# A change to a kernel

A Trainium2 kernel in Tile. Each change is traced through the code before it is run; then its result is given, and at the end why.

## The inputs

From the reference program:

~~~python
D_MODEL = 1024
BATCH = 1
SEQ = 512
DEPTH = 1
D_CONV = D_MODEL // 2
CONV_WIDTH = 31
GROUP_DIM = 64
N_HEADS = 8
N_KV_HEADS = 2
HEAD_DIM = 64
D_ATTN = N_HEADS * HEAD_DIM
D_KV = N_KV_HEADS * HEAD_DIM
WINDOW = 128
BLOCK = 128
D_IN = 2 * D_CONV + D_ATTN + 2 * D_KV
N_GROUPS = 4
EXPERTS_PER_GROUP = 8
N_EXPERTS = N_GROUPS * EXPERTS_PER_GROUP
TOP_K = 2
D_EXPERT = D_MODEL // 4
ALPHA = (2.0 * DEPTH) ** 0.25
BETA = (8.0 * DEPTH) ** -0.25
EPS = 1e-5
NEG_INF = -1e30
kernel_name = "hymba_conformer_swa_sink_hmoe_deepnorm_adaln"
_drawn_inputs = setup_inputs
def setup_inputs(seed: int = 0) -> dict:
    key = jax.random.key(seed)
    ks = jax.random.split(key, 32)
    L, D = DEPTH, D_MODEL
    nrm = lambda k, shp, s: jax.random.normal(k, shp, jnp.float32) * s
    col_scale = jnp.concatenate([
        jnp.full((2 * D_CONV,), BETA), jnp.ones((D_ATTN + D_KV,)), jnp.full((D_KV,), BETA)])
    return {
        "x": nrm(ks[0], (BATCH, SEQ, D), 1.0),
        "c": nrm(ks[1], (BATCH, D), 1.0),
        "w_ada": nrm(ks[2], (L, D, 6 * D), 0.5 * D ** -0.5),
        "b_ada": nrm(ks[3], (L, 6 * D), 0.02),
        "w_in": nrm(ks[4], (L, D, D_IN), D ** -0.5) * col_scale,
        "b_in": nrm(ks[5], (L, D_IN), 0.02),
        "conv_w": nrm(ks[6], (L, CONV_WIDTH, D_CONV), CONV_WIDTH ** -0.5),
        "conv_b": nrm(ks[7], (L, D_CONV), 0.02),
        "conv_ln_g": 1.0 + nrm(ks[8], (L, D_CONV), 0.02),
        "conv_ln_b": nrm(ks[9], (L, D_CONV), 0.02),
        "conv_out_g": 1.0 + nrm(ks[10], (L, D_CONV), 0.02),
        "sinks": nrm(ks[11], (L, N_HEADS), 0.5),
        "attn_out_g": 1.0 + nrm(ks[12], (L, D_ATTN), 0.02),
        "w_out": nrm(ks[13], (L, D_CONV + D_ATTN, D), (D_CONV + D_ATTN) ** -0.5 * BETA),
        "b_out": nrm(ks[14], (L, D), 0.02),
        "ln1_g": 1.0 + nrm(ks[15], (L, D), 0.02),
        "ln1_b": nrm(ks[16], (L, D), 0.02),
        "w_router_group": nrm(ks[17], (L, D, N_GROUPS), D ** -0.5),
        "b_router_group": nrm(ks[18], (L, N_GROUPS), 0.01),
        "w_router_expert": nrm(ks[19], (L, D, N_EXPERTS), D ** -0.5),
        "b_router_expert": nrm(ks[20], (L, N_EXPERTS), 0.01),
        "w_gate": nrm(ks[21], (L, N_EXPERTS, D, D_EXPERT), D ** -0.5 * BETA),
        "w_up": nrm(ks[22], (L, N_EXPERTS, D, D_EXPERT), D ** -0.5 * BETA),
        "w_down": nrm(ks[23], (L, N_EXPERTS, D_EXPERT, D), D_EXPERT ** -0.5 * BETA),
        "ln2_g": 1.0 + nrm(ks[24], (L, D), 0.02),
        "ln2_b": nrm(ks[25], (L, D), 0.02),
    }
def setup_inputs(seed=0):
    import zlib
    import numpy as np
    out = dict(_drawn_inputs(seed))
    spreads = {}
    factors = {'b_ada': 4.806,
     'b_in': 5.545,
     'conv_b': 7.882,
     'conv_ln_g': 8.0,
     'conv_ln_b': 8.0,
     'conv_out_g': 8.0,
     'sinks': 8.0,
     'attn_out_g': 8.0,
     'b_out': 8.0,
     'ln1_g': 2.848,
     'ln1_b': 2.85,
     'w_router_group': 4.556,
     'b_router_group': 8.0,
     'w_router_expert': 4.519,
     'b_router_expert': 8.0,
     'w_gate': 4.15,
     'w_up': 3.991,
     'w_down': 4.012,
     'ln2_g': 2.859,
     'ln2_b': 2.806}
    for name, (base, spread) in spreads.items():
        noise = np.random.default_rng([zlib.crc32(name.encode()), seed]).standard_normal(out[name].shape)
        drawn = base * np.exp(spread * noise) if base else spread * noise
        out[name] = __import__('jax').numpy.asarray(drawn.astype(out[name].dtype))
    for name, factor in factors.items():
        out[name] = (out[name] * factor).astype(out[name].dtype)
    return out
~~~

## The kernel

This version passes the check below. Parts that the changes do not touch are left out, as marked.

~~~python
from contextlib import ExitStack
import concourse.bass as bass
import concourse.tile as tile
from concourse import mybir
from concourse.masks import make_identity
from concourse._compat import with_exitstack
F32 = mybir.dt.float32
F32R = mybir.dt.float32r
BF = mybir.dt.bfloat16
I32 = mybir.dt.int32
U32 = mybir.dt.uint32
AF = mybir.ActivationFunctionType
# ... lines 13 to 15 left out
P = 128
SEQ = 512
D = 1024
NB = 4
KD = 8
NE = 32
FE = 256
# ... lines 23 to 27 left out
NOSLOT = 4096.0
@with_exitstack
def hymba_block(ctx, tc, x, c, w_ada, b_ada, w_in, b_in, conv_w, conv_b, conv_ln_g, conv_ln_b,
# ... lines 31 to 37 left out
    def pool(name, bufs=1, **kw):
        return ctx.enter_context(tc.tile_pool(name=name, bufs=bufs, **kw))
    cst = pool("cst")
    ringW = pool("ringW", NRW)
    ringS = pool("ringS", NRS)
    dram = pool("dram", space=bass.MemoryType.DRAM)
    ps1 = ExitStack()
    ps = ps1.enter_context(tc.tile_pool(name="ps", bufs=1, space=bass.MemoryType.PSUM))
    mid = ExitStack()
    pm_ = mid.enter_context(tc.tile_pool(name="mid", bufs=1))
# ... lines 48 to 55 left out
    def pstp(name):
        return ps.tile([P, 512], F32, tag="tp", name=name, bufs=2)
    def w4(name, dt=F32):
        return pr.tile([P, D], dt, tag="w4", name=name, bufs=4)
    def k2(name, dt=F32):
        return ph.tile([P, 512], dt, tag="k2", name=name, bufs=3)
    def bcast(ap, n):
        return bass.AP(tensor=ap.tensor, offset=ap.offset, ap=[[0, n]] + [list(a) for a in ap.ap])
    V, S, T, G = nc.vector, nc.scalar, nc.tensor, nc.gpsimd
    class Ring:
        def __init__(self, pl, n):
            self.pl, self.n, self.todo, self.out, self.end = pl, n, [], 0, 0
        def push(self, key, load):
            self.todo.append((key, load))
            self.pump()
        def pump(self):
            while self.todo and self.out < self.end + self.n:
                key, load = self.todo.pop(0)
                ck[key] = self.pl.tile([P, 2048], F32, tag="ck", name="ck_" + "_".join(map(str, key)))
                load(ck[key])
# ... lines 76 to 79 left out
    ck = {}
    RW, RS = Ring(ringW, NRW), Ring(ringS, NRS)
    stc = k2("stc")[0:24, 0:P]
    stg = k2("stg")[0:64, 0:P]
    V.memset(stg, 0.0)
    for i, src in enumerate((c[0], b_ada[0:1024], b_ada[1024:2048])):
        nc.sync.dma_start(stc[8 * i:8 * i + 8, :], src.rearrange("(k p) -> k p", p=P))
    rows = {}
    nrow = [0]
    def stage_rows(key, src, n):
        r = nrow[0]
        rows[key] = r
        nrow[0] += n
        S.dma_start(stg[r:r + n, :], src)
    xacc = cst.tile([P, NB, D], F32, name="xacc")
    for b in range(NB):
        nc.sync.dma_start(xacc[:, b, :], x[b * P:(b + 1) * P, :])
    def load_ada0(a, i):
        def go(t):
            src = w_ada[2 * i * P:2 * (i + 1) * P, 0:2048].rearrange("(kk p) (v h n) -> p kk v h n", kk=2, v=2, h=2)
            tv = t.rearrange("p (kk v n) -> p kk v n", kk=2, v=2)
            for kk in range(2):
                nc.sync.dma_start(tv[:, kk], src[:, kk, :, a, :])
        return go
    def load_in(c0, c1=None):
        def go(t):
            tv = t.rearrange("p (k c) -> p k c", k=KD)
            if c1 is None:
                nc.sync.dma_start(tv, w_in[:, c0:c0 + 256].rearrange("(k p) c -> p k c", p=P))
            else:
                for s, c_ in enumerate((c0, c1)):
# ... lines 111 to 134 left out
    for key, src in (("bq", b_in[0, 1024:1536]), ("ag", attn_out_g[0])):
        r = nrow[0]
        rows[key] = r
        nrow[0] += 4
        sv = src.rearrange("(s j c) -> s j c", s=2, j=4)
        for s in range(2):
            S.dma_start(stg[r:r + 4, s * 64:(s + 1) * 64], sv[s])
    cws = k2("cws")[0:TAPS, :]
    S.dma_start(cws, conv_w[0])
    ident = cst.tile([P, P], F32, name="ident")
    make_identity(nc, ident)
    identb = cst.tile([P, P], BF, name="identb")
    G.tensor_copy(identb, ident)
    sel = cst.tile([P, 2], F32, name="sel")
    V.tensor_add(sel, ident[:, 0:64:32], ident[:, 64:128:32])
# ... lines 150 to 158 left out
    G.affine_select(out=triu, in_=onesb, pattern=[[1, P]], compare_op=ALU.is_gt, fill=0.0,
                    base=0, channel_multiplier=-1)
    maskf = k2("maskf")[:, 0:256]
    V.memset(maskf, 0.0)
    G.affine_select(out=maskf[:, 0:128], in_=maskf[:, 0:128], pattern=[[1, P]],
                    compare_op=ALU.is_gt, fill=BIGN, base=0, channel_multiplier=-1)
    G.affine_select(out=maskf[:, 128:256], in_=maskf[:, 128:256], pattern=[[-1, P]],
                    compare_op=ALU.is_ge, fill=BIGN, base=0, channel_multiplier=1)
    maskb = cst.tile([P, 256], BF, name="maskb")
    G.tensor_copy(maskb, maskf)
    iota1 = cst.tile([P, 512], F32, name="iota1")
    G.iota(iota1, pattern=[[1, 512]], base=1, channel_multiplier=0, allow_small_or_imprecise_dtypes=True)
    iota0 = cst.tile([P, 32], F32, name="iota0")
    G.iota(iota0, pattern=[[1, 32]], base=0, channel_multiplier=0, allow_small_or_imprecise_dtypes=True)
    epst = cst.tile([P, 1], F32, name="epst")
    V.memset(epst, EPS)
    mhalf = cst.tile([P, 1], F32, name="mhalf")
    V.memset(mhalf, -0.5)
# ... lines 177 to 183 stand in the diff
    V.tensor_copy(colc, tp[:, 0:24])
    sil = cst.tile([P, KD], F32, name="sil")
    S.activation(sil, colc[:, 0:KD], AF.Silu)
    crep = cst.tile([P, KD, 32], F32, name="crep")
    V.tensor_copy(crep, sil[:, :, None].to_broadcast([P, KD, 32]))
    bsc1 = cst.tile([P, KD], F32, name="bsc1")
    V.tensor_scalar(bsc1, colc[:, 16:24], 1.0, None, op0=ALU.add)
    tp = pstp("tp_stg")
    T.transpose(tp[:, 0:64], stg, ident[0:64, 0:64])
    col = cst.tile([P, 64], F32, name="col")
    V.tensor_copy(col, tp[:, 0:64])
    def C(key, i=0, n=1):
        r = rows[key] + i
        return col[:, r:r + n]
    cw = cst.tile([P, NB, 32], F32, name="cw")
    tp = pstp("tp_cw")
    for g in range(4):
        T.transpose(tp[:, g * 32:g * 32 + TAPS], cws[:, g * P:(g + 1) * P], ident[:TAPS, :TAPS])
    V.tensor_copy(cw[:, :, 0:TAPS], tp[:, :P].rearrange("p (g t) -> p g t", t=32)[:, :, 0:TAPS])
    xT = ph.tile([P, KD, SEQ], F32, tag="b16", name="xT", bufs=1)
    def x_t(k):
        tp = pstp("tp_x")
        for b in range(NB):
            T.transpose(tp[:, b * P:(b + 1) * P], xacc[:, b, k * P:(k + 1) * P], ident)
        (V.tensor_copy if k % 2 else S.copy)(xT[:, k, :], tp)
    def ada0(acc, a, i):
        t = ck["a0", a, i].rearrange("p (kk v n) -> p kk v n", kk=2, v=2)
        for kk in range(2):
            for v in range(2):
                j = 2 * kk + v
                T.matmul(acc[j * 32:(j + 1) * 32, :], crep[:, 2 * i + kk, :], t[:, kk, v, :], start=i == 0,
                         stop=i == 3, tile_position=(0, j * 32))
# ... lines 216 to 218 left out
    def finish0(acc, a):
        ms = k2("ms0")
        V.tensor_copy(ms, acc)
        pc = pstp("pc0")[:, 0:8]
        for q in range(4):
            T.matmul(pc[:, 2 * q:2 * q + 2], ms[:, q * P:(q + 1) * P], sel, start=True, stop=True)
        pv = pc.rearrange("p (q v) -> p v q", v=2)
        ks = slice(4 * a, 4 * a + 4)
        V.tensor_add(sc1[:, ks], pv[:, 1, :], bsc1[:, ks])
        V.tensor_add(sh1[:, ks], pv[:, 0, :], colc[:, 8 + 4 * a:12 + 4 * a])
    hh = pi.tile([P, KD, SEQ], F32R, name="hh")
    hl = pi.tile([P, KD, SEQ], F32R, name="hl")
    def h_hi(k):
        S.activation(hh[:, k, :], xT[:, k, :], AF.Identity, bias=sh1[:, k:k + 1], scale=sc1[:, k:k + 1])
    def h_lo(k):
        V.tensor_scalar(xT[:, k, :], xT[:, k, :], sc1[:, k:k + 1], sh1[:, k:k + 1], op0=ALU.mult, op1=ALU.add)
        V.tensor_sub(hl[:, k, :], xT[:, k, :], hh[:, k, :].bitcast(F32))
    vp = pm_.tile([P, 4, 30 + SEQ], F32, name="vp")
    V.memset(vp[:, :, 0:30], 0.0)
    kT = pm_.tile([P, SEQ], F32, name="kT")
    vt = pm_.tile([P, NB, P], F32, name="vt")
    units = []
    def src_u(g, half):
        return lambda: [ck["u", g].rearrange("p (k c) -> p k c", k=KD)[:, :, half * P:(half + 1) * P]]
    def src_q(j):
        return lambda: [ck["q", s].rearrange("p (k c) -> p k c", k=KD)[:, :, j * 64:(j + 1) * 64] for s in range(2)]
    def src_kv(half):
        return lambda: [ck["kv",].rearrange("p (k c) -> p k c", k=KD)[:, :, half * P:(half + 1) * P]]
    def split(u, a):
# ... lines 248 to 251 left out
        for i, src in enumerate(srcs):
            cs = slice(i * w, (i + 1) * w)
            S.activation(hi[:, :, cs], src[:, 4 * a:4 * a + 4, :], AF.Copy)
            V.tensor_sub(lo[:, :, cs], src[:, 4 * a:4 * a + 4, :], hi[:, :, cs].bitcast(F32))
        return hi, lo
    def mm(acc, w, a):
        hi, lo = w
        for i, (l, r) in enumerate(((hi, hh), (lo, hh), (hi, hl))):
            for k in range(4):
                T.matmul(acc, l[:, k, :], r[:, 4 * a + k, :], start=a == 0 and i == 0 and k == 0,
                         stop=a == 1 and i == 2 and k == 3)
    vtaps, ptaps = [], []
    def conv_groups(gs):
        yps = {}
        def v(g, j):
            if j == 0:
                V.tensor_scalar(y[:, g, :], vp[:, g, 0:SEQ], cw[:, g, 0:1], C("cb", g), op0=ALU.mult, op1=ALU.add)
            else:
                V.scalar_tensor_tensor(y[:, g, :], vp[:, g, j:j + SEQ], cw[:, g, j:j + 1], y[:, g, :],
                                       op0=ALU.mult, op1=ALU.add)
        def p(g, j):
            if j == 1:
                yps[g] = pm_.tile([P, SEQ], F32, tag="yp", name="yp", bufs=2)
                S.activation(yps[g], vp[:, g, j:j + SEQ], AF.Copy, scale=cw[:, g, j:j + 1])
                return
            t = pm_.tile([P, SEQ], F32, tag="yt", name="yt", bufs=2)
            S.activation(t, vp[:, g, j:j + SEQ], AF.Copy, scale=cw[:, g, j:j + 1])
            G.tensor_tensor(yps[g], yps[g], t, op=ALU.add)
        def m(g):
            G.tensor_tensor(y[:, g, :], y[:, g, :], yps[g], op=ALU.add)
        vs = [0] + list(range(NPT + 1, TAPS))
        vtaps.extend(lambda g=g, j=j: v(g, j) for j in vs for g in gs)
        ptaps.extend(lambda g=g, j=j: p(g, j) for j in range(1, NPT + 1) for g in gs)
        ptaps.extend(lambda g=g: m(g) for g in gs)
    def fill(nv, np_):
        for lst, n in ((vtaps, nv), (ptaps, np_)):
            for _ in range(min(n, len(lst))):
                lst.pop(0)()
    held = {}
    def post_ua(g, acc):
        held[g] = acc
    def post_ub(g, acc):
        sg = pm_.tile([P, 512], F32, tag="sg", name="sg", bufs=2)
        S.activation(sg, acc, AF.Sigmoid, bias=C("bu", 4 + g))
        V.scalar_tensor_tensor(vp[:, g, 30:], held[g], C("bu", g), sg, op0=ALU.add, op1=ALU.mult)
# ... lines 297 to 304 left out
        S.activation(kT, acc, AF.Identity, bias=C("bkv", 0))
    def post_v(acc):
        vT = pm_.tile([P, 512], F32, tag="sg", name="vT", bufs=2)
        S.activation(vT, acc, AF.Identity, bias=C("bkv", 1))
        tp = pstp("tp_v")
        for b in range(NB):
            T.transpose(tp[:, b * P:(b + 1) * P], vT[:, b * P:(b + 1) * P], ident)
        V.tensor_copy(vt.rearrange("p b c -> p (b c)"), tp)
        RW.done()
    for g in range(4):
        units.append((f"u{g}a", src_u(g, 0), lambda a, g=g: post_ua(g, a)))
        units.append((f"u{g}b", src_u(g, 1), lambda a, g=g: post_ub(g, a)))
    for j in range(4):
        units.append((f"q{j}", src_q(j), lambda a, j=j: post_q(j, a)))
    units.append(("k", src_kv(0), post_k))
    units.append(("v", src_kv(1), post_v))
    modd = dram.tile([2, 4, 512], F32, name="modd")
    flat = modd.rearrange("s j n -> s (j n)")
    def later():
        for s in (1, 2):
            acc = psB(f"ada{s}")
            ms = k2(f"ms{s}")
            for j in range(4):
                S.dma_start(ms[j * 32:(j + 1) * 32, :], bcast(b_ada[s * 2048 + j * 512:s * 2048 + (j + 1) * 512], 32))
            for k in range(KD):
                t = ck["a", s, k]
                for j in range(4):
                    T.matmul(acc[j * 32:(j + 1) * 32, :], crep[:, k, :], t[:, j * 512:(j + 1) * 512],
                             start=k == 0, stop=k == KD - 1, tile_position=(0, j * 32))
# ... lines 334 to 341 left out
    def step(n):
        for _ in range(n):
# ... lines 344 to 379 left out
    y = ph.tile([P, KD, SEQ], F32, tag="b16", name="y", bufs=1)
# ... lines 381 to 387 left out
    for i, (u, a) in enumerate(half):
# ... lines 389 to 394 left out
        if a:
            units[u][2](accs[u])
        fill(NVF, NPF)
    sinkb = cst.tile([P, 8], F32, name="sinkb")
    S.dma_start(sinkb, bcast(sinks[0], P))
    brb = cst.tile([P, 40], F32, name="brb")
    V.memset(brb[:, 4:8], -3e38)
    S.dma_start(brb[:, 0:4], bcast(b_rg[0], P))
    S.dma_start(brb[:, 8:40], bcast(b_re[0], P))
    wr = cst.tile([P, KD, 40], F32, name="wr")
    V.memset(wr[:, :, 4:8], 0.0)
    S.dma_start(wr[:, :, 0:4], w_rg[0].rearrange("(p k) g -> p k g", k=KD))
    S.dma_start(wr[:, :, 8:40], w_re[0].rearrange("(p k) g -> p k g", k=KD))
    l1g = cst.tile([P, KD], F32, name="l1g")
    S.dma_start(l1g, ln1_g[0].rearrange("(p k) -> p k", k=KD))
# ... lines 410 to 415 stand in the diff
    S.dma_start(sc2, flat[1, 0:1024].rearrange("(p k) -> p k", k=KD))
    inp.close()
    att = ExitStack()
    pa_ = att.enter_context(tc.tile_pool(name="att", bufs=1, side="right", reuse_waits="tile"))
    def load_wo(o):
        def go(t):
            tv = t.rearrange("p (k c) -> p k c", k=2)
            if o < 2:
                nc.sync.dma_start(tv, w_out[o * 256:(o + 1) * 256, :].rearrange("(k p) c -> p k c", p=P))
            else:
                wv = w_out[512:1024, :].rearrange("(s j c) n -> s c j n", s=2, j=4)
                for s in range(2):
                    nc.sync.dma_start(tv[s * 64:(s + 1) * 64], wv[s][:, 2 * (o - 2):2 * (o - 1), :])
        return go
    for o in range(4):
        RS.push(("wo", o), load_wo(o))
    wo = [ck["wo", i // 2][:, (i % 2) * D:(i % 2 + 1) * D] for i in range(KD)]
# ... lines 433 to 439 left out
        S.activation(rt, pm, AF.Ln, bias=epst)
        S.activation(rt, rt, AF.Exp, scale=-0.5)
# ... lines 442 to 445 left out
    def scores(b):
        k0 = 0 if b else 1
        keys = slice((b - 1 + k0) * P, (b + 1) * P)
        mb = maskb[:, None, k0 * P:].to_broadcast([P, 2, 256 - k0 * P])
        sp = []
        for h in range(2):
            two = [psA("sc").rearrange("p (j n) -> p j n", j=2) for s in range(2)]
            for s in range(2):
                T.matmul(two[s][:, :, k0 * P:], identb, mb, start=True, stop=False, skip_group_check=True)
            for j in range(2):
                for s in range(2):
                    r = slice(s * 64, (s + 1) * 64)
                    T.matmul(two[s][:, j, k0 * P:], qT[r, 2 * h + j, b * P:(b + 1) * P], kT[r, keys],
                             start=False, stop=True, tile_position=(s * 64, 0), skip_group_check=True)
            sp += two
        st_[b] = sp
    def soft(b):
# ... lines 463 to 466 left out
        es = pa_.tile([P, 8], F32, tag="es", name="es", bufs=2)
        rs = pa_.tile([P, 8], F32, tag="rs", name="rs", bufs=2)
        for h in range(2):
            hs = slice(4 * h, 4 * h + 4)
            for i in (2 * h, 2 * h + 1):
                V.tensor_reduce(nm[:, 2 * i:2 * i + 2], sp[i][:, :, k0 * P:], axis=AX.X, op=ALU.max)
            V.scalar_tensor_tensor(nm[:, hs], nm[:, hs], 0.125, sinkj[:, hs], op0=ALU.mult, op1=ALU.max)
            V.tensor_sub(es[:, hs], sinkj[:, hs], nm[:, hs])
            V.tensor_scalar(nm[:, hs], nm[:, hs], -1.0, None, op0=ALU.mult)
# ... lines 476 to 480 left out
            S.activation(es[:, hs], es[:, hs], AF.Exp)
        for h in range(2):
            hs = slice(4 * h, 4 * h + 4)
            V.tensor_add(rs[:, hs], rs[:, hs], es[:, hs])
            V.reciprocal(rs[:, hs], rs[:, hs])
            for i in (2 * h, 2 * h + 1):
                for j in range(2):
                    q = 2 * i + j
                    V.tensor_scalar(ex[:, i, j, k0 * P:], ex[:, i, j, k0 * P:], rs[:, q:q + 1], None, op0=ALU.mult)
        st_[b] = ex
    def values(b):
# ... lines 492 to 494 left out
        for kt in range(k0, 2):
            for s in range(2):
                tp = pstp("tp_p")
                for j in range(4):
                    T.transpose(tp[:, j * P:(j + 1) * P], ex[:, 2 * (j // 2) + s, j % 2, kt * P:(kt + 1) * P], ident)
                pT = pa_.tile([P, 512], F32, tag="pT", name="pT", bufs=4)
                (V.tensor_copy if s else S.copy)(pT, tp)
                pts[kt, s] = pT
        po = psB("po")
        for kt in range(k0, 2):
            for s in range(2):
                T.matmul(po[s * 64:(s + 1) * 64, :], vt[:, b - 1 + kt, s * 64:(s + 1) * 64], pts[kt, s],
                         start=kt == k0, stop=kt == 1, tile_position=(0, s * 64))
# ... lines 508 to 510 left out
    def att_rms(b):
        po, sq = st_[b]
        pm = pstp("pm")
        T.matmul(pm, bd, sq, start=True, stop=True)
# ... lines 515 to 517 left out
    def conv_mean():
        pm = pstp("lnm")
        for g in range(4):
            T.matmul(pm, on512, y[:, g, :], start=g == 0, stop=g == 3)
# ... lines 522 to 524 left out
    def conv_norm():
        pv = pstp("lnv")
        for g in range(4):
            T.matmul(pv, on512, vp[:, g, 0:512], start=g == 0, stop=g == 3)
# ... lines 529 to 531 left out
    def conv_silu():
        for g in range(4):
            i = S.activation(y[:, g, :], y[:, g, :], AF.Silu, bias=C("cbb", g), scale=C("cg", g))
# ... lines 535 to 540 left out
    def conv_rms():
        pms = []
        for g in range(4):
            pms.append(psA("rm"))
            T.matmul(pms[g], bd, vp[:, g, 0:512], start=True, stop=True)
        for g in range(4):
            rt = rstd(pms[g], "rtr")
            V.scalar_tensor_tensor(y[:, g, :], y[:, g, :], C("cog", g), rt, op0=ALU.mult, op1=ALU.mult)
# ... lines 549 to 571 left out
    for j in range(4):
        G.tensor_scalar(wo[4 + j], wo[4 + j], C("ag", j), None, op0=ALU.mult)
    if "yc" in dbg:
        nc.sync.dma_start(dbg["yc"], y)
    mid.close()
    att.close()
    ringB = pool("ringB", NRB, reuse_waits="tile")
    rws = ExitStack()
    pr = rws.enter_context(tc.tile_pool(name="rows", bufs=1, side="right", reuse_waits="tile"))
    row = {}
    for nm_, src in (("g1", flat[0, 0:1024]), ("bo", b_out[0]), ("lg", ln1_g[0]), ("lb", ln1_b[0])):
        row[nm_] = pr.tile([P, D], F32, name="r" + nm_)
        nc.sync.dma_start(row[nm_], bcast(src, P))
    G.tensor_tensor(row["bo"], row["bo"], row["g1"], op=ALU.mult)
    for b in range(NB):
# ... lines 587 to 618 stand in the diff
    prk = psm[:, 0:128].rearrange("p (b e) -> p b e", b=NB)
    pcn = psm[:, 128:160]
    pls = psm[:, 192:352].rearrange("p (b c) -> p b c", b=NB)
    psl = psA("psl")[:, 0:32]
    Gc = cst.tile([P, KD], F32, name="Gc")
    Bc = cst.tile([P, KD], F32, name="Bc")
    Aall = cst.tile([P, NB, 32], BF, name="Aall")
    def router_weights():
        V.tensor_scalar(sc2, sc2, 1.0, None, op0=ALU.add)
        V.tensor_mul(Gc, l1g, sc2)
        V.tensor_mul(Bc, l1b, sc2)
        V.tensor_add(Bc, Bc, sh2)
        Bb = w4("Bb").rearrange("p (k t) -> p k t", k=KD)
        V.tensor_copy(Bb, Bc[:, :, None].to_broadcast([P, KD, P]))
        pl = pstp("tp_rb")
        for k in range(KD):
            T.matmul(pl[:, 0:40], Bb[:, k, :], wr[:, k, :], start=k == 0, stop=k == KD - 1)
        V.tensor_add(brb, brb, pl[:, 0:40])
        V.tensor_mul(wr, wr, Gc[:, :, None].to_broadcast([P, KD, 40]))
# ... lines 638 to 640 left out
    def oproj(b, hf):
        t = xacc[:, b, :]
        if hf == 0:
            sx[b, "st"] = small("st", 12)
        st = sx[b, "st"]
        fs = slice(hf * 512, (hf + 1) * 512)
        po = psA("po")
        for i, k in enumerate([4, 5, 6, 7, 0, 1, 2, 3]):
            T.matmul(po, y[:, k, b * P:(b + 1) * P], wo[k][:, fs], start=i == 0, stop=i == KD - 1)
        tm = k2("tm")
        V.tensor_mul(tm, po, row["g1"][:, fs])
        V.tensor_add(t[:, fs], t[:, fs], tm)
        V.bn_stats(st[:, hf * 6:(hf + 1) * 6], t[:, fs])
    def norm1(b):
# ... lines 655 to 658 left out
        V.tensor_scalar(ve, mv[:, 1:2], EPS, None, op0=ALU.add)
        rst = small("rst", 1)
        G.tensor_tensor(rst, ve, mhalf, op=ALU.pow)
        nmr = small("nmr", 1)
        V.scalar_tensor_tensor(nmr, mv[:, 0:1], -1.0, rst, op0=ALU.mult, op1=ALU.mult)
# ... lines 664 to 666 left out
        h = P if b < NB - 1 else P // 2
        S.activation(xhv[:, 0:h], tv[:, 0:h], AF.Identity, bias=nmr, scale=rst)
        if h < P:
            V.tensor_scalar(xhv[:, h:], tv[:, h:], rst, nmr, op0=ALU.mult, op1=ALU.add)
        nc.sync.dma_start(xhd[b * P:(b + 1) * P, :], xh)
        G.tensor_tensor(tv, xhv, row["lg"].rearrange("t (p k) -> t p k", k=KD), op=ALU.mult)
        G.tensor_tensor(t, t, row["lb"], op=ALU.add)
        sx[b, "xh"] = xh
    def logits(b, pl):
        xh = sx[b, "xh"]
        xhT = w4("xhT").rearrange("p (k t) -> p k t", k=KD)
        for hf in range(2):
            tp = pstp("tp_h")
            for q in range(4):
                T.transpose(tp[:, q * P:(q + 1) * P], xh[:, (4 * hf + q) * P:(4 * hf + q + 1) * P], ident)
            (V.tensor_copy if hf else S.copy)(xhT[:, 4 * hf:4 * hf + 4, :].rearrange("p k t -> p (k t)"), tp)
        for k in range(KD):
            T.matmul(pl, xhT[:, k, :], wr[:, k, :], start=k == 0, stop=k == KD - 1)
    def route(bs, pl, back):
# ... lines 686 to 688 left out
        V.tensor_add(lg, pl, brb[:, None, :].to_broadcast([P, n, 40]))
# ... lines 690 to 698 left out
        V.tensor_tensor(om, iota0[:, None, 0:4].to_broadcast([P, n, 4]), gf[:, :, None].to_broadcast([P, n, 4]),
                        op=ALU.not_equal)
        em = small("em", 32 * n).rearrange("p (b c) -> p b c", b=n)
        for i in range(n):
            V.scalar_tensor_tensor(em[:, i, :].rearrange("p (g e) -> p g e", g=4),
                                   om[:, i, :, None].to_broadcast([P, 4, 8]), BIGN,
                                   lg[:, i, 8:40].rearrange("p (g e) -> p g e", g=4), op0=ALU.mult, op1=ALU.add)
# ... lines 706 to 714 left out
        V.tensor_tensor(E, iota0[:, None, :].to_broadcast([P, 2 * n, 32]), ef[:, :, None].to_broadcast([P, 2 * n, 32]),
                        op=ALU.is_equal)
# ... lines 717 to 719 left out
        V.tensor_sub(dd[:, :, 0:4], lg[:, :, 0:4], g8[:, :, 0:1].to_broadcast([P, n, 4]))
        V.tensor_sub(dd[:, :, 4:6], e8[:, :, 0:2], e8[:, :, 0:1].to_broadcast([P, n, 2]))
        S.activation(dd, dd, AF.Exp)
        back()
        for b in bs:
            T.matmul(prk[:, b, :], triu, Aall[:, b, :], start=True, stop=b == 0, skip_group_check=True)
            for bb in range(b):
                T.matmul(prk[:, b, :], onesb, Aall[:, bb, :], start=False, stop=bb == b - 1, skip_group_check=True)
        gs = small("gs", n)
        V.tensor_reduce(gs, dd[:, :, 0:4], axis=AX.X, op=ALU.add)
        es = small("es", n)
        V.tensor_reduce(es, dd[:, :, 4:6], axis=AX.X, op=ALU.add)
        V.tensor_mul(es, es, gs)
        V.reciprocal(es, es)
        w2 = small("w2", 2 * n).rearrange("p (b k) -> p b k", k=2)
        V.tensor_mul(w2, dd[:, :, 4:6], es[:, :, None].to_broadcast([P, n, 2]))
        V.tensor_copy(s4[:, b0:b0 + n, :, 1].bitcast(F32R), w2)
        V.tensor_sub(s4[:, b0:b0 + n, :, 2], w2, s4[:, b0:b0 + n, :, 1])
        rk = small("rk", 2 * n)
        for i, b in enumerate(bs):
            rt = small("rt", 64).rearrange("p (k e) -> p k e", k=2)
            V.tensor_mul(rt, E[:, 2 * i:2 * i + 2, :], prk[:, b:b + 1, :].to_broadcast([P, 2, 32]))
            V.tensor_reduce(rk[:, 2 * i:2 * i + 2], rt, axis=AX.X, op=ALU.add)
        V.tensor_scalar(rk, rk, 1.0, None, op0=ALU.add)
        for i, b in enumerate(bs):
            L = pr.tile([P, 2, 4, 32], F32R, tag="L", name="L", bufs=2)
            for k in range(2):
                V.tensor_tensor(L[:, k], E[:, 2 * i + k, None, :].to_broadcast([P, 4, 32]),
                                s4[:, b, k, :, None].to_broadcast([P, 4, 32]), op=ALU.mult)
            Rs = []
            for k in range(2):
                R = k2("R", F32R)
                V.tensor_scalar(R, iota1, rk[:, 2 * i + k:2 * i + k + 1], None, op0=ALU.is_equal)
                Rs.append(R)
            for k in range(2):
                first, last = b == 0 and k == 0, b == NB - 1 and k == 1
                for j in range(4):
                    T.matmul(psl[j * 32:(j + 1) * 32, :], Rs[k][:, 0:32].bitcast(F32),
                             L[:, k, :, 8 * j:8 * j + 8].bitcast(F32), start=first, stop=last, tile_position=(0, j * 32), skip_group_check=True)
            for k in range(2):
                first, last = b == 0 and k == 0, b == NB - 1 and k == 1
                T.matmul(ptab, L[:, k].rearrange("p a e -> p (a e)"), Rs[k], start=first, stop=last, skip_group_check=True)
    def nothing():
        pass
    for b in range(NB):
        oproj(b, 0)
        if b == 0:
            router_weights()
        if b:
# ... lines 769 to 775 stand in the diff
    NS = 8 + 4 * 32
    tk = cst.tile([P, NS], F32, name="tk")
# ... lines 778 to 791 stand in the diff
            t = mo.tile([P, D], F32, name=f"xg{n}_{i}")
            G.memset(t, 0.0)
            lst.append(t)
    def gather(slot, t):
        G.indirect_dma_start(out=t, out_offset=None, in_=xhd,
                             in_offset=bass.IndirectOffsetOnAxis(ap=idx[:, slot:slot + 1], axis=0),
                             bounds_check=SEQ - 1, oob_is_err=False)
    gather(0, xgb[0])
    for b in range(NB):
        T.matmul(pcn, onesb, Aall[:, b, :], start=b == 0, stop=b == NB - 1, skip_group_check=True)
    cnt = cst.tile([P, 32], I32, name="cnt")
    V.tensor_copy(cnt, pcn)
# ... lines 804 to 811 stand in the diff
        T.transpose(psx[:, j * P:(j + 1) * P], tab[:, 32 + j * P:32 + (j + 1) * P], ident)
# ... lines 813 to 819 stand in the diff
        nc.sync.dma_start(dbg["x1d"].rearrange("(b p) n -> p b n", p=P), xacc)
        nc.sync.dma_start(dbg["tk"], tk)
        nc.sync.dma_start(dbg["gt"], gt)
        nc.sync.dma_start(dbg["cnt"], cnt)
# ... lines 824 to 833 stand in the diff
        for hf in range(2):
            tp = psR("tp_g")
# ... lines 836 to 843 stand in the diff
            k = 4 + q
# ... lines 845 to 924 stand in the diff
                              skip_runtime_bounds_check_because="counts of 512 tokens")
    def fetch(q, j):
        e = 8 * j + q
        with tc.If(count(e, [ET.Pool]) > 32):
            gather(8 + e, xgx[j])
    def more(q, j, n):
        e = 8 * j + q
        def block(i):
            with tc.If(n > 32 + P * i):
                xt = to_xt(xgx[j])
# ... lines 935 to 944 stand in the diff
            ns[q] = [count(8 * j + q, ENG) for j in range(4)]
    counts(0)
    for j in range(4):
        fetch(0, j)
# ... lines 949 to 968 stand in the diff
        mv = mo.tile([P, 2], F32, tag="mvf", name="mvf", bufs=2)
        V.bn_aggr(mv, st)
        ve = mo.tile([P, 1], F32, tag="vef", name="vef", bufs=2)
        V.tensor_scalar(ve, mv[:, 1:2], EPS, None, op0=ALU.add)
        rst = mo.tile([P, 1], F32, tag="rstf", name="rstf", bufs=2)
        G.tensor_tensor(rst, ve, mhalf, op=ALU.pow)
        nmr = mo.tile([P, 1], F32, tag="nmrf", name="nmrf", bufs=2)
        V.scalar_tensor_tensor(nmr, mv[:, 0:1], -1.0, rst, op0=ALU.mult, op1=ALU.mult)
        S.activation(t, t, AF.Identity, bias=nmr, scale=rst)
# ... lines 978 to 983 stand in the diff
NPF = 3
NRW = 3
NRS = 5
NRB = 7
_INS = ['x', 'c', 'w_ada', 'b_ada', 'w_in', 'b_in', 'conv_w', 'conv_b', 'conv_ln_g', 'conv_ln_b',
        'conv_out_g', 'sinks', 'attn_out_g', 'w_out', 'b_out', 'ln1_g', 'ln1_b', 'w_router_group',
        'b_router_group', 'w_router_expert', 'b_router_expert', 'w_gate', 'w_up', 'w_down', 'ln2_g', 'ln2_b']
_OUTS = [((1, 512, 1024), 'float32')]
def kernel(**inputs):
    import numpy as _np
    import concourse.bacc as _bacc
    from concourse.bass_utils import run_bass_kernel_spmd as _run
    nc = _bacc.Bacc("TRN2", target_bir_lowering=False, num_devices=1)
    arrays, args = {}, []
    for name in _INS:
        a = _np.ascontiguousarray(inputs[name])
        arrays[f"in_{name}_dram"] = a
        args.append(nc.dram_tensor(f"in_{name}_dram", a.shape, mybir.dt.from_np(a.dtype), kind="ExternalInput").ap())
    for i, (shape, dtype) in enumerate(_OUTS):
        dt = mybir.dt.from_np(_np.dtype(dtype))
        args.append(nc.dram_tensor(f"out_{i}_dram", shape, dt, kind="ExternalOutput").ap())
# ... lines 1005 to 1008 left out
~~~

## The check

Each version is built for the chip and then run in the instruction-level simulator with its race detector on. The run must end, and the outputs must be finite and agree with the reference within bounds. A version can fail by a data race, a semaphore race, a deadlock, NaN or inf, wrong values, a read of memory that it has not written, or a refusal by the build. The simulator fills memory that was never written with NaN and refuses most reads of bytes that still belong to an earlier tile. Tile gives a tile its slot at its first write; tiles of one tag take their slots in the order in which the code first writes them, while other ready work may be reordered; a deadlock over slots is found when the kernel is built.

## Change 1, to the kernel above

~~~diff
--- before.py
+++ after.py
@@ -177,7 +177,10 @@
     s4 = cst.tile([P, NB, 2, 4], F32, name="s4")
     V.memset(s4, 1.0)
     for k in range(2):
-        G.iota(s4[:, :, k, 0], pattern=[[P, NB]], base=1, channel_multiplier=1, allow_small_or_imprecise_dtypes=True)
+        for i, r in ((0, 1), (3, 1 + k * SEQ)):
+            G.iota(s4[:, :, k, i], pattern=[[P, NB]], base=r, channel_multiplier=1,
+                   allow_small_or_imprecise_dtypes=True)
+    ybuf = dram.tile([2 * SEQ, D], F32, name="ybuf")
     tp = pstp("tp_stc")
     T.transpose(tp[:, 0:24], stc, ident[0:24, 0:24])
     colc = cst.tile([P, 24], F32, name="colc")
@@ -410,6 +413,11 @@
     l1b = cst.tile([P, KD], F32, name="l1b")
     S.dma_start(l1b, ln1_b[0].rearrange("(p k) -> p k", k=KD))
     step(99)
+    zt = k2("zt")
+    G.memset(zt, 0.0)
+    yz = ybuf.rearrange("(r p) (h n) -> p r h n", p=P, h=2)
+    for r in range(8):
+        S.dma_start(yz[:, r], zt[:, None, :].to_broadcast([P, 2, 512]))
     sh2 = cst.tile([P, KD], F32, name="sh2")
     sc2 = cst.tile([P, KD], F32, name="sc2")
     S.dma_start(sh2, flat[0, 1024:2048].rearrange("(p k) -> p k", k=KD))
@@ -587,32 +595,33 @@
         V.scalar_tensor_tensor(xacc[:, b, :], xacc[:, b, :], ALPHA, row["bo"], op0=ALU.mult, op1=ALU.add)
     G.tensor_scalar(row["lg"], row["lg"], ALPHA, None, op0=ALU.mult)
     G.tensor_scalar(row["lb"], row["lb"], ALPHA, None, op0=ALU.mult)
-    seq = [ringW] * NRW + [ringS] * (NRS - 4) + [ringB] * NRB + [ringS] * 4
-    NR = len(seq)
-    nck = [0]
+    gseq = [ringW] * NRW + [ringB] * NRB
+    dseq = [ringS] * NRS
+    nck = {"g": 0, "d": 0}
     W = {}
-    def echunk(name):
-        r = seq[nck[0] % NR]
-        nck[0] += 1
-        return r.tile([P, 2048], F32, tag="ck", name=name)
+    def echunk(kind, name, dt=F32):
+        r = gseq if kind == "g" else dseq
+        t = r[nck[kind] % len(r)].tile([P, 2048], dt, tag="ck", name=name)
+        nck[kind] += 1
+        return t
     def load_gu(e, a):
-        t = echunk(f"gu{e}_{a}").rearrange("p (m k f) -> p m k f", m=2, k=4)
+        t = echunk("g", f"gu{e}_{a}").rearrange("p (m k f) -> p m k f", m=2, k=4)
         for m, w in enumerate((w_gate, w_up)):
             nc.sync.dma_start(t[:, m], w[e].rearrange("(p k) f -> p k f", k=KD)[:, 4 * a:4 * a + 4, :])
         W[e, a] = t
     def load_dn(e):
-        t = echunk(f"dn{e}").rearrange("p (k n) -> p k n", k=2)
+        t = echunk("d", f"dn{e}").rearrange("p (k n) -> p k n", k=2)
         nc.sync.dma_start(t, w_down[e].rearrange("(k p) n -> p k n", p=P))
         W[e, 2] = t
     loads = []
     for q in range(8):
-        es = [8 * j + q for j in range(4)]
-        for e in es:
-            loads += [lambda e=e, a=a: load_gu(e, a) for a in range(2)] + [lambda e=e: load_dn(e)]
-    def emit_loads(upto):
-        while loads and nck[0] < upto:
-            loads.pop(0)()
-    emit_loads(NR - 4)
+        for e in [8 * j + q for j in range(4)]:
+            loads += [(2, 0, lambda e=e: [load_gu(e, a) for a in range(2)]), (0, 1, lambda e=e: load_dn(e))]
+    def emit_loads(ng, nd):
+        while loads and nck["g"] + loads[0][0] <= ng and nck["d"] + loads[0][1] <= nd:
+            loads.pop(0)[2]()
+    NG, ND = len(gseq), len(dseq)
+    emit_loads(NG, NRS - 4)
     xhd = dram.tile([SEQ, D], F32, name="xhd")
     ptab = psB("ptab")
     psm = psB("psm")
@@ -769,7 +778,7 @@
             logits(b - 1, pls[:, b - 1, :])
         oproj(b, 1)
         norm1(b)
-    emit_loads(NR)
+    emit_loads(NG, ND)
     route([0, 1, 2], pls[:, 0:3, :], nothing)
     logits(3, pls[:, 3, :])
     route([3], pls[:, 3:4, :], nothing)
@@ -778,14 +787,16 @@
     gt = cst.tile([P, NS], F32, name="gt")
     ixa = cst.tile([P, NS], F32, name="ixa")
     idx = cst.tile([P, NS], I32, name="idx")
-    def index(c0, c1):
-        V.tensor_scalar(ixa[:, c0:c1], tk[:, c0:c1], 0.0, NOSLOT, op0=ALU.is_equal, op1=ALU.mult)
-        V.scalar_tensor_tensor(idx[:, c0:c1], tk[:, c0:c1], -1.0, ixa[:, c0:c1], op0=ALU.add, op1=ALU.add)
+    def index(ix, src, c0, c1):
+        V.tensor_scalar(ixa[:, c0:c1], src[:, c0:c1], 0.0, NOSLOT, op0=ALU.is_equal, op1=ALU.mult)
+        V.scalar_tensor_tensor(ix[:, c0:c1], src[:, c0:c1], -1.0, ixa[:, c0:c1], op0=ALU.add, op1=ALU.add)
     V.tensor_copy(tk[:, 0:8], psl[:, 0:8])
-    index(0, 8)
+    index(idx, tk, 0, 8)
     rws.close()
     p1.close()
     mo = pool("mo", side="right", reuse_waits="tile")
+    wk = mo.tile([P, NS], F32, name="wk")
+    idw = mo.tile([P, NS], I32, name="idw")
     xgb, xgx = [], []
     for lst, n in ((xgb, 2), (xgx, 4)):
         for i in range(n):
@@ -804,8 +815,10 @@
     tab = mo.tile([P, 544], F32, name="tab")
     V.memset(tab[:, 512:544], 0.0)
     V.tensor_copy(tab[:, 0:512], ptab)
-    bsl = mo.tile([P, 16], F32, name="bsl")
-    V.tensor_copy(bsl, psl[:, 8:24])
+    bsl = mo.tile([P, 24], F32, name="bsl")
+    V.tensor_copy(bsl, psl[:, 8:32])
+    V.tensor_copy(wk[:, 0:8], bsl[:, 16:24])
+    index(idw, wk, 0, 8)
     V.tensor_add(gt[:, 0:8], bsl[:, 0:8], bsl[:, 8:16])
     psx = pstp("tp_sx")
     for j in range(4):
@@ -813,7 +826,9 @@
     xsl = mo.tile([P, 4, 4, 32], F32, name="xsl")
     V.tensor_copy(xsl.rearrange("p j a e -> p (j a e)"), psx)
     V.tensor_copy(tk[:, 8:NS].rearrange("p (j e) -> p j e", j=4), xsl[:, :, 0, :])
-    index(8, NS)
+    index(idx, tk, 8, NS)
+    V.tensor_copy(wk[:, 8:NS].rearrange("p (j e) -> p j e", j=4), xsl[:, :, 3, :])
+    index(idw, wk, 8, NS)
     V.tensor_add(gt[:, 8:NS].rearrange("p (j e) -> p j e", j=4), xsl[:, :, 1, :], xsl[:, :, 2, :])
     if "xhd" in dbg:
         nc.sync.dma_start(dbg["xhd"], xhd)
@@ -824,10 +839,14 @@
     ps1.close()
     pe = pool("pe", space=bass.MemoryType.PSUM, reuse_waits="tile")
     def psR(name):
-        return pe.tile([P, 512], F32, tag="r", name=name, bufs=7)
+        return pe.tile([P, 512], F32, tag="r", name=name, bufs=8)
     ctx.enter_context(tc.manual_schedule())
     g2r = mo.tile([P, D], F32, name="g2r")
     S.dma_start(g2r, bcast(flat[1, 1024:2048], P))
+    sel4 = mo.tile([P, 32], F32, name="sel4")
+    V.tensor_add(sel4, ident[:, 0:32], ident[:, 32:64])
+    V.tensor_add(sel4, sel4, ident[:, 64:96])
+    V.tensor_add(sel4, sel4, ident[:, 96:128])
     def to_xt(xg, nm="x", between=None):
         xt = mo.tile([P, KD, P], F32, name="xt" + nm)
         tps = []
@@ -836,8 +855,8 @@
             for q in range(4):
                 T.transpose(tp[:, q * P:(q + 1) * P], xg[:, (4 * hf + q) * P:(4 * hf + q + 1) * P], ident)
             tps.append(tp)
-        if between:
-            between()
+            if between and hf == 0:
+                between()
         for q in range(4):
             S.activation(xt[:, q, :], tps[0][:, q * P:(q + 1) * P], AF.Identity, bias=Bc[:, q:q + 1],
                          scale=Gc[:, q:q + 1])
@@ -845,80 +864,71 @@
             V.tensor_scalar(xt[:, k, :], tps[1][:, q * P:(q + 1) * P], Gc[:, k:k + 1], Bc[:, k:k + 1],
                             op0=ALU.mult, op1=ALU.add)
         return xt
-    def gated(gu, up, n):
-        a = mo.tile([P, FE], F32, tag="a", name="a", bufs=2)[:, 0:n]
-        S.activation(a, gu, AF.Silu)
-        V.tensor_mul(a, a, up)
-        return a
-    def a_t(a, at, ks):
-        tp = psR("tp_a")
-        for i in range(len(ks)):
-            T.transpose(tp[:, i * P:(i + 1) * P], a[:, i * P:(i + 1) * P], ident)
-        V.tensor_copy(at[:, ks[0]:ks[-1] + 1, :].rearrange("p k t -> p (k t)"), tp[:, 0:len(ks) * P])
     def new_at():
         return mo.tile([P, 2, P], F32, tag="at", name="at", bufs=2)
+    scatters = []
+    def scatter(slot, y):
+        i = G.indirect_dma_start(out=ybuf, out_offset=bass.IndirectOffsetOnAxis(ap=idw[:, slot:slot + 1], axis=0),
+                                 in_=y, in_offset=None, bounds_check=2 * SEQ - 1, oob_is_err=False)
+        for o in scatters:
+            tc.declare_no_dep(i.ins, o.ins, reason="rows of other slots")
+        scatters.append(i)
+    def put(slot, pys):
+        y = mo.tile([P, D], F32, tag="y", name="y", bufs=2)
+        for n in range(2):
+            fs = slice(n * 512, (n + 1) * 512)
+            V.scalar_tensor_tensor(y[:, fs], pys[n], gt[:, slot:slot + 1], g2r[:, fs], op0=ALU.mult, op1=ALU.mult)
+        scatter(slot, y)
+    last = {}
     def one_hot(slot):
-        oh = mo.tile([P, SEQ], F32R, tag="oh", name="oh", bufs=2)
+        oh = last["r"][:, 0:512]
         V.tensor_scalar(oh, iota1, tk[:, slot:slot + 1], None, op0=ALU.is_equal)
         return oh
     def scaled(slot, py, n):
-        yg = mo.tile([P, 512], F32, tag="yg", name="yg", bufs=2)
-        yh = mo.tile([P, 512], F32R, tag="yh", name="yh", bufs=2)
+        yg = last["f"][:, n * 512:(n + 1) * 512]
+        yh = last["r"][:, 512 + n * 512:1024 + n * 512]
+        yl = last["l"][:, n * 512:512 + n * 512]
         V.scalar_tensor_tensor(yg, py, gt[:, slot:slot + 1], g2r[:, n * 512:(n + 1) * 512], op0=ALU.mult, op1=ALU.mult)
         S.activation(yh, yg, AF.Copy)
-        yl = mo.tile([P, 512], F32R, tag="yl", name="yl", bufs=2)
         (G if n else V).tensor_tensor(yl, yg, yh.bitcast(F32), op=ALU.subtract)
         return yh, yl
-    def combine(oh, ys):
-        for n in range(2):
-            fs = slice(n * 512, (n + 1) * 512)
-            pcs = [psR("pc") for b in range(NB)]
-            for i in range(2):
-                for b, pc in enumerate(pcs):
+    def combine(oh, ys, after=None):
+        for b in range(NB):
+            for n in range(2):
+                fs = slice(n * 512, (n + 1) * 512)
+                pc = psR("pc")
+                for i in range(2):
                     T.matmul(pc, oh[:, b * P:(b + 1) * P], ys[n][i], start=i == 0, stop=i == 1)
-            for b, pc in enumerate(pcs):
                 V.tensor_add(xacc[:, b, fs], xacc[:, b, fs], pc)
-    def base(q, es, xt, mid, nxt):
-        oh = one_hot(q)
-        gu = pe.tile([P, 512], F32, name="gub")
-        for k in range(KD):
-            for j, e in enumerate(es):
-                T.matmul(gu[j * 32:(j + 1) * 32, :], xt[:, k, j * 32:(j + 1) * 32], W[e, k // 4][:, :, k % 4, :],
-                         start=k == 0, stop=k == KD - 1, tile_position=(0, j * 32))
-            if k == 3:
-                mid()
-        a = gated(gu[:, 0:FE], gu[:, FE:2 * FE], FE)
+            if after:
+                after(b)
+    def extra(slot, e, xt, fin):
         at = new_at()
-        xt = nxt(lambda: a_t(a, at, [0, 1]))
-        ys = []
-        for n in range(2):
-            py = psR("py")
-            for k in range(2):
-                for j, e in enumerate(es):
-                    T.matmul(py[j * 32:(j + 1) * 32, :], at[:, k, j * 32:(j + 1) * 32],
-                             W[e, 2][:, k, n * 512:(n + 1) * 512], start=k == 0, stop=k == 1,
-                             tile_position=(0, j * 32))
-            ys.append(scaled(q, py, n))
-        combine(oh, ys)
-        return xt
-    def extra(slot, e, xt):
-        oh = one_hot(slot)
-        at = new_at()
+        oh = one_hot(slot) if fin else None
+        def a_t(a, k):
+            tp = psR("tp_a")
+            T.transpose(tp[:, 0:P], a, ident)
+            V.tensor_copy(at[:, k, :], tp[:, 0:P])
         gus = [psR("gu0"), psR("gu1")]
         for h in range(2):
             for k in range(KD):
                 T.matmul(gus[h][:, 0:FE], xt[:, k, :], W[e, k // 4][:, :, k % 4, h * P:(h + 1) * P],
                          start=k == 0, stop=k == KD - 1)
                 if h and k == 4:
-                    a_t(a, at, [0])
-            a = gated(gus[h][:, 0:P], gus[h][:, P:FE], P)
+                    a_t(a, 0)
+            a = mo.tile([P, P], F32, tag="a", name="a", bufs=2)
+            S.activation(a, gus[h][:, 0:P], AF.Silu)
+            V.tensor_mul(a, a, gus[h][:, P:FE])
         pys = [psR("py0"), psR("py1")]
         for k in range(2):
             if k:
-                a_t(a, at, [1])
+                a_t(a, 1)
             for n in range(2):
                 T.matmul(pys[n], at[:, k, :], W[e, 2][:, k, n * 512:(n + 1) * 512], start=k == 0, stop=k == 1)
-        combine(oh, [scaled(slot, pys[n], n) for n in range(2)])
+        if fin:
+            combine(oh, [scaled(slot, pys[n], n) for n in range(2)])
+        else:
+            put(slot, pys)
     ENG = [ET.PE, ET.Activation, ET.DVE, ET.Pool]
     def count(e, engines):
         return nc.values_load(cnt[0:1, e:e + 1], min_val=0, max_val=SEQ, engines=engines,
@@ -935,10 +945,40 @@
                 if i < 3:
                     with tc.If(n > 32 + P * (i + 1)):
                         gather(8 + 32 * (i + 1) + e, xgx[j])
-                extra(8 + 32 * i + e, e, xt)
+                extra(8 + 32 * i + e, e, xt, q == 7)
                 if i < 3:
                     block(i + 1)
         block(0)
+    def base_gu(e, j, xt, mid):
+        gp = psR("gp")
+        for a in range(2):
+            for i in range(4):
+                T.matmul(gp[i * 32:(i + 1) * 32, :], xt[:, 4 * a + i, j * 32:(j + 1) * 32], W[e, a][:, :, i, :],
+                         start=a == 0, stop=a == 1, tile_position=(0, i * 32))
+            if a == 0:
+                mid()
+        gs = mo.tile([P, 512], F32, tag="gs", name="gs", bufs=2)
+        (V.tensor_copy if j % 2 else S.copy)(gs, gp)
+        return gs
+    def base_a(gs, at, j):
+        ag = psR("ag")[:, 0:128]
+        for i in range(4):
+            T.matmul(ag[:, i * 32:(i + 1) * 32], gs[:, i * P:(i + 1) * P], sel4, start=True, stop=True)
+        sg = mo.tile([P, 64], F32, tag="sg", name="sg", bufs=2)
+        S.activation(sg, ag[:, 0:64], AF.Silu)
+        V.tensor_tensor(at[:, :, j * 32:(j + 1) * 32], sg.rearrange("p (k t) -> p k t", k=2),
+                        ag[:, 64:128].rearrange("p (k t) -> p k t", k=2), op=ALU.mult)
+    def base_down(es, at):
+        pys = []
+        for n in range(2):
+            py = psR("py")
+            for k in range(2):
+                for j, e in enumerate(es):
+                    T.matmul(py[j * 32:(j + 1) * 32, :], at[:, k, j * 32:(j + 1) * 32],
+                             W[e, 2][:, k, n * 512:(n + 1) * 512], start=k == 0, stop=k == 1,
+                             tile_position=(0, j * 32))
+            pys.append(py)
+        return pys
     ns = {}
     def counts(q):
         if q < 8:
@@ -949,20 +989,46 @@
     xt = to_xt(xgb[0], "b")
     for q in range(8):
         es = [8 * j + q for j in range(4)]
-        if q < 7:
-            gather(q + 1, xgb[(q + 1) % 2])
-        for j in range(4):
+        at = mo.tile([P, 2, P], F32, tag="atb", name="atb", bufs=2)
+        gs = None
+        if q == 7:
+            last["r"] = echunk("g", "last_r", F32R)
+            last["l"] = echunk("g", "last_l", F32R)
+            last["f"] = echunk("d", "last_f")
+            oh = None
+        for j, e in enumerate(es):
+            if j == 0 and q < 7:
+                gather(q + 1, xgb[(q + 1) % 2])
+            pend = gs
+            gs = base_gu(e, j, xt, lambda: pend and base_a(pend, at, j - 1))
+            if j == 2:
+                counts(q + 1)
             more(q, j, ns[q][j])
             if q < 7:
                 fetch(q + 1, j)
-        xt = base(q, es, xt, lambda: counts(q + 1),
-                  (lambda f: to_xt(xgb[(q + 1) % 2], "b", f)) if q < 7 else (lambda f: f()))
-        emit_loads(12 * (q + 1) + NR)
-    rows2 = echunk("rw").rearrange("p (a n) -> p a n", a=2)
+            emit_loads(NG + 8 * q + 2 * (j + 1), ND + 4 * q)
+        if q < 7:
+            xt = to_xt(xgb[(q + 1) % 2], "b", lambda: base_a(gs, at, 3))
+        else:
+            base_a(gs, at, 3)
+        pys = base_down(es, at)
+        if q < 7:
+            put(q, pys)
+        emit_loads(NG + 8 * (q + 1), ND + 4 * (q + 1))
+    yb = []
+    for b in range(NB):
+        yb.append(echunk("g", "yb").rearrange("p (k n) -> p k n", k=2))
+        for k in range(2):
+            nc.sync.dma_start(yb[b][:, k, :], ybuf[k * SEQ + b * P:k * SEQ + (b + 1) * P, :])
+    rows2 = echunk("g", "rw").rearrange("p (a n) -> p a n", a=2)
     for i, src in enumerate((ln2_g[0], ln2_b[0])):
-        S.dma_start(rows2[:, i, :], bcast(src, P))
-    for b in range(NB):
+        nc.sync.dma_start(rows2[:, i, :], bcast(src, P))
+    oh = one_hot(7)
+    ys = [scaled(7, pys[n], n) for n in range(2)]
+    def final(b):
         t = xacc[:, b, :]
+        G.tensor_tensor(yb[b][:, 0, :], yb[b][:, 0, :], yb[b][:, 1, :], op=ALU.add)
+        V.tensor_add(t, t, yb[b][:, 0, :])
         st = mo.tile([P, 12], F32, tag="stf", name="stf", bufs=2)
         for hf in range(2):
             V.bn_stats(st[:, hf * 6:(hf + 1) * 6], t[:, hf * 512:(hf + 1) * 512])
@@ -978,6 +1044,7 @@
         V.tensor_mul(t, t, rows2[:, 0, :])
         V.tensor_add(t, t, rows2[:, 1, :])
         nc.sync.dma_start(out[b * P:(b + 1) * P, :], t)
+    combine(oh, ys, final)
 TCK = dict(schedule_with_timeline_sim=True)
 NPT = 15
 NVF = 4
~~~

### Trace

1. Hunks in order.
- `s4` component 3 becomes an iota, and DRAM tile `ybuf` [1024,1024] appears.
- `zt` (tag k2) is zeroed and copied over `ybuf` by eight DMAs.
- The weight ring splits into `gseq` (3 ringW + 7 ringB) and `dseq` (5 ringS).
- `index` takes its source and target, with new `wk` and `idw`. `bsl` widens to 24.
- `psR` grows from 7 to 8 banks and `gub` goes. `sel4` is new, and `between` moves into the `hf` loop.
- `scatter`/`put` replace the one-hot combine, except at q=7, which uses the `last` chunks.
- `base` splits into `base_gu`, `base_a`, `base_down`.
- The main loop and the tail change, with `yb` read back from `ybuf`.

2. Is component 3 the right row? `base=r` is 1+512k, with partition step 1 and block step 128, so it is 512k+token+1, from 1 to 1024. `L` multiplies it by one-hot `E`; each slot receives a single nonzero, so the sum is that value. `L` is F32R, and values to 1023 need ten significant bits where tokens to 511 needed nine. The Trainium skill does not give F32R's width; the hi/lo pairs in the code show rounding, so a small risk stays. `V.memset(s4, 1.0)` precedes the iotas on the same tile and Tile orders them.

3. `psl` columns are 4 components × 8. `bsl` copies 8:32, so component 1 is 0:8, component 2 is 8:16 and component 3 is 16:24. The `gt` lines still add 1 and 2, and `wk[:, 0:8]` takes 3. For extras, `xsl[:, :, 3, :]` has the same layout as component 0. An empty slot has wk=0, so idw=-1+4096=4095, above `bounds_check` 1023, and is skipped. All 136 columns of `idw` and `wk` are written: 0:8, then 8:NS.

4. Zeroing: `yz[:, r]` is [P,2,512], and the source repeats `zt` by a zero step. A DMA source may repeat, as the DMA page in the Trainium skill allows, and the destination names each element once. Eight r × 128 rows cover all 1024, so rows never scattered read as zero.

5. Ring arithmetic. Initial `emit_loads(10, 1)`: gu0 (g=2), dn0 (d=1), gu1 (g=4), then dn1 is blocked at d=2>1. One ringS slot is used while `wo` holds four. After the `norm1` loop and before `route`, `emit_loads(10, 5)` loads experts 0 to 4 of the order.
- q=0, j=0: limit g=12, d=5. Gu pair 5 is emitted into slots 0 and 1, whose chunks `base_gu` and `more` at j=0 have read. Then dn5 blocks.
- End of q=0: limits 18 and 9, so nine pairs are present; q=1 needs indices 4 to 7.
- q=3 end: limits 42 and 21, 21 pairs; q=4 needs 16 to 19.
- q=6 end: limits 66 and 33, so all 64 g and 32 d are out.
A dn slot is overwritten only after `base_down` of its q, since the d limit holds at 5+4q inside the j loop. No load waits for a later reader.

6. The `last` chunks: g indices 64 and 65 take ringB slots of 54 and 55 (q=6, j=3); d index 32 takes that of 27 (q=6, j=3). All those readers stand earlier. `yb` are 66 to 69, replacing 56 to 59 (q=7, j=0 and 1), whose readers precede too. `rw` is 70 in ringW, replacing 60 (q=7, j=2). RingB then holds 63 to 69, exactly seven.

7. Could a first write inside an If lose the slot wait when the branch is skipped? `one_hot` in `extra(..., fin)` writes `last["r"]` under `tc.If`, then `one_hot(7)` writes it outside. The old readers are PE instructions of q=6, j=3. DVE has already run `V.tensor_copy(gs, gp)` for j=3, which waits on the later of those base matmuls, and `put(6, pys)` waits for the down matmuls. Extra matmuls of q=6, j=3 are themselves followed by a DVE `put` in their branch. The physical order therefore exists without that wait.

8. Slices: oh 0:512, yh 512:1024 and 1024:1536 of `last["r"]`; yl `n * 512:512 + n * 512` gives 0:512 and 512:1024; yg likewise. All lie within 2048 and are disjoint. Every slice is written before `combine` reads it.

9. Arithmetic of `base_gu`: for a=0,1 and i=0..3, group i accumulates k=i and k=4+i, with start at a=0 and stop at a=1. The moving operand `W[e, a][:, :, i, :]` is 2×256=512 columns, one bank. Column tiles 0, 32, 64, 96 write separate quadrants. `sel4[p,t]` is 1 when p mod 32 = t, so the second matmul sums the four groups and transposes: `ag` 0:64 is gate (two halves × 32 tokens), 64:128 up. Four start=True groups share that bank, but each is a single matmul, so clearing bits harms no sum. `V.tensor_tensor` takes one PSUM input. `at` has f=k·128+p, matching `load_dn`.

10. The closures: `pend and base_a(pend, at, j - 1)` runs inside the same j. j=0: None, skipped. j=1 handles 0, j=3 handles 2; the last, j=3, runs from `to_xt` at hf=0 or directly at q=7. All four column blocks of `at` precede `base_down`. `gs` has two buffers: the previous one is read in `mid` before the new copy.

11. PSUM: pool `ps` is closed, and `pe` has only tag r, 8 × 2 KiB = 8 banks. The stretch from `to_xt` to `base_down` is two `tp_g`, one `ag`, two `py`: five. At q=7, `py` is consumed by `scaled` before the pcs cycle round. The eighth request always finds a reader already issued. SBUF in `mo` loses oh, yg, yh, yl (16384 B) and 1024 B of `a`; it gains y 8192, gs 4096, atb 2048, sg 512 and about 1250 B, so it shrinks.

12. Order on `ybuf`: each scatter is declared independent of earlier scatters. Do rows overlap? Each (k, token) owns one slot, so in-range rows are distinct; q=7 slots are never scattered. Base put for q, partition 32j+t, uses `gt`, `idw` column q, consistent with `tk`. Whichever scatter runs first must follow the zero DMAs, an ordinary tracked dependency; later ones sit on the same Pool queue behind that wait, so they issue after it.

13. Does the readback wait for every scatter? The declaration covers only scatter pairs; `nc.sync.dma_start(yb[b]...)` against scatters is untouched. Completion is not FIFO, so the readback must know each one complete. `y` has two buffers, so older scatters are finished through slot reuse; only the final ones depend on the reader's tracking. Whether the tracker retains every such writer is builder behaviour that no printed line shows. No line removes the edge.

14. `counts(q + 1)` at j==2 runs before `more(q, 2)`, but those values are in `ns[q]`, untouched. `gather(q + 1)` writes `xgb[(q + 1) % 2]`, last read by `to_xt` at the end of q-1. `xt` for q+1 follows all `base_gu` reads. DVE waits on scatter n before writing `y` for n+2; Pool waits on DVE only for earlier puts: no cycle.

15. Tail: `final(b)` runs after both halves of block b are combined, adds the two `yb` halves, then normalises. Every contribution is added once.

16. Weighing: no fault closes on printed lines. The riskiest access is the unordered scatters into `ybuf` with the readback behind them; distinct rows (`reason="rows of other slots"`, one slot per token and choice) and the undeclared reader edge close it. A race would be the likeliest failure, then rounding of indices. The forecast is a pass.

Verdict before the run: it passes the check (chance of passing: 73 in 100).

### Result

The version passed the check.

## Why change 1 passed

A near version deadlocked:

~~~text
DeadlockException: Deadlock detected!
Tile last_r_11152 (needed by I-11166, BassTileConditionalBlock from kernel.py::943) is waiting for a slot of tag 'ck' of pool 'ringB' (bufs=7); only 5 of that tag's slots are held (by gu15_0_10182, gu15_1_10185, gu31_1_11146, gu7_0_9888, gu7_1_9891), but this control-flow block can't start until as many are free as its body uses.
Tile yb_12836 (needed by I-12837, InstDMACopy from kernel.py::1022) is waiting for a slot of tag 'ck' of pool 'ringS' (bufs=5); all of that tag's slots are held by dn15_11133, dn23_11141, dn31_11149, dn7_9894, yb_12833.
[cut]
~~~

From that version to this one:

~~~diff
--- before.py
+++ after.py
@@ -995,5 +995,5 @@
             last["r"] = echunk("g", "last_r", F32R)
             last["l"] = echunk("g", "last_l", F32R)
-            last["f"] = echunk("g", "last_f")
+            last["f"] = echunk("d", "last_f")
             oh = None
         for j, e in enumerate(es):
@@ -1018,5 +1018,5 @@
     yb = []
     for b in range(NB):
-        yb.append(echunk("d", "yb").rearrange("p (k n) -> p k n", k=2))
+        yb.append(echunk("g", "yb").rearrange("p (k n) -> p k n", k=2))
         for k in range(2):
             nc.sync.dma_start(yb[b][:, k, :], ybuf[k * SEQ + b * P:k * SEQ + (b + 1) * P, :])
~~~

The easiest place to break was the first `tc.If` block at q=7. There `extra(..., q == 7)` first writes all three `last` tiles, so they take their slots inside the block. The message gives the rule: a control-flow block cannot start "until as many are free as its body uses".

Before `last_r`, the newest seven `ringB` tiles are g 54 to 59 and 63. Indices 54 and 55 belong to expert 30 (q=6, j=3), whose readers stand earlier. The other five are exactly the message's list: `gu7_0`, `gu7_1`, `gu15_0`, `gu15_1`, `gu31_1`. Two slots are therefore free.

The near version's `echunk("g", "last_f")` made the body need three. The third would have to come from those five: `gu7`'s two the block itself (likely `more(7, 0, ...)`) reads through `W[e, k // 4]`, and the other three are read by q=7 work behind it. Neither could go first.

Here `echunk("d", "last_f")` is d index 32, taking the `ringS` slot of d 27, expert 30's down weights, already read. The block needs two of `ringB` and one of `ringS`, and all are free.

The second line of the message, `yb` waiting on `ringS`, is likely a consequence: the stuck block and later q=7 work hold those `dn` tiles. With `echunk("g", "yb")`, the `yb` tiles take 66 to 69 over 56 to 59. Whether that second move was needed was not run.

On a chip. No chip run of this version is shown, and a pass in the simulator leaves that open.

The trace in hindsight. Step 6 decided it: its indices 64, 65 and d 32, with earlier owners already read, recount correctly. Step 7 saw the first write under `tc.If` but asked about a lost wait, not about room for the whole block; step 16 ranked the scatters riskiest instead.

Step 14 is false twice. "last read by `to_xt` at the end of q-1": that buffer is last read at the end of q-2 (for q=1, before the loop). "Pool waits on DVE only for earlier puts": Pool also waits for DVE's `yg` in `scaled` and for `ve` before the `pow`.

For the simulator, the result settles step 2's doubt over F32R rounding; on step 13's question about the readback of `ybuf` it shows only that no race was reported on the paths that ran.

To carry over. When ring tiles get their first write inside a `tc.If` body, count per tag of each pool how many slots that body uses, and check that as many are free without releasing any tile the block or later code still reads.
